# A change to a kernel

A Trainium2 kernel in raw Bass. Each change is traced through the code before it is run; then its result is given, and at the end why.

## The inputs

From the reference program:

~~~python
D_MODEL = 1024
BATCH = 1
SEQ = 256
DEPTH = 2
N_MIXERS = 2
N_SB_LAYERS = (DEPTH + 1) // 2
N_MLA_LAYERS = DEPTH // 2
Q_BLOCK = 128
EPS = 1e-6
SB_HEADS = 16
SB_HEAD_DIM = D_MODEL // SB_HEADS
MLA_HEADS = 16
MLA_Q_LORA = 256
MLA_KV_LORA = 128
MLA_NOPE_DIM = 64
MLA_ROPE_DIM = 32
MLA_V_DIM = 64
ROPE_THETA = 10000.0
D_FF = 2816
FFN_RESIDUAL_WEIGHT = 0.5
N_NORMS_PER_LAYER = 6
N_A_LAYERS = DEPTH // 2
N_B_LAYERS = DEPTH - N_A_LAYERS
M_HEADS = 4
M_DV = D_MODEL // M_HEADS
M_DK = M_DV // 2
M_CHUNK = 64
GATE_CAP = 15.0
M_QK_W = M_HEADS * M_DK
M_V_W = M_HEADS * M_DV
M_IN_COLS = 2 * M_QK_W + 2 * M_V_W + 2 * M_HEADS
M_SPLITS = [M_QK_W, 2 * M_QK_W, 2 * M_QK_W + M_V_W, 2 * M_QK_W + 2 * M_V_W, 2 * M_QK_W + 2 * M_V_W + M_HEADS]
A_HEAD_DIM = 64
A_Q_HEADS = D_MODEL // A_HEAD_DIM
A_KV_HEADS = 4
A_GROUP = A_Q_HEADS // A_KV_HEADS
WINDOW = 128
ROPE_DIM = A_HEAD_DIM // 4
ROPE_THETA_2 = 500000.0
D_FF_2 = 4 * D_MODEL
PLE_DIM = 256
LN_EPS = 1e-5
def setup_inputs(seed=0):
    out = dict(first_inputs(seed))
    for name, value in second_inputs(seed + 1).items():
        if name != "x":
            out[name + "_2"] = value
    return out
def setup_inputs(seed=0):
    import zlib
    import numpy as np
    out = dict(_drawn_inputs(seed))
    spreads = {}
    factors = {'a_b_igate_2': 64.0,
     'a_head_norm_g_2': 36.907,
     'kv_b_2': 8.0,
     'b_b_q_2': 50.167,
     'b_sinks_2': 8.0,
     'b_b_o_2': 4.262,
     'ple_b_gate_2': 8.0}
    for name, (base, spread) in spreads.items():
        noise = np.random.default_rng([zlib.crc32(name.encode()), seed]).standard_normal(out[name].shape)
        drawn = base * np.exp(spread * noise) if base else spread * noise
        out[name] = __import__('jax').numpy.asarray(drawn.astype(out[name].dtype))
    for name, factor in factors.items():
        out[name] = (out[name] * factor).astype(out[name].dtype)
    return out
~~~

## The kernel

This version passes the check below. Parts that the changes do not touch are left out, as marked.

~~~python
from contextlib import ExitStack
import numpy as np
import concourse.bass as bass
from concourse import mybir
F32 = mybir.dt.float32
F32R = mybir.dt.float32r
I32 = mybir.dt.int32
ALU = mybir.AluOpType
ACT = mybir.ActivationFunctionType
AX = mybir.AxisListType
P = 128
S = 256
T = S // P
D = 1024
KD = D // P
BANK = 512
RAW = 2
RING = 4
UNIT = 2048
GW = 256
FF = 2816
FG = FF // GW
FF2 = 4096
MG = FF2 // GW
EPS = 1e-6
LN_EPS = 1e-5
HEADS = 16
# ... lines 28 to 30 left out
NG = 12 * KD + 3
# ... lines 32 to 61 left out
def build(nc, a, out):
    ctx = ExitStack()
    with ctx:
# ... lines 65 to 70 left out
        xT = sb("turned_halves", [P, 2, KD, S], F32R)
        xTh, xTl = xT[:, 0], xT[:, 1]
# ... lines 73 to 107 left out
        acc = ctx.enter_context(nc.psum_tensor("acc", [P, T, D], F32))
        wk = ctx.enter_context(nc.psum_tensor("wk", [P, 4, BANK], F32))
# ... lines 110 to 135 left out
        mix_high = sem("mixed_turned_high")
        mix_kept = sem("mixed_turned_kept")
        turned = sem("turned")
        turned_high = sem("turned_high_ready")
        turned_kept = sem("turned_kept")
# ... lines 141 to 167 left out
        def col_units(w):
            return w.rearrange("(k p) (g n) -> g p k n", p=P, n=GW)
# ... lines 170 to 205 left out
        def ring(tensor, u):
            if tensor is raw:
# ... lines 208 to 236 left out
        def column_half(c):
            return slice(c * BANK, (c + 1) * BANK)
# ... lines 239 to 303 left out
        def sb_out(j, r=slice(0, S)):
            if j < 6:
                return hTh[:, j // 2, j % 2, r], hTl[:, j // 2, j % 2, r]
            return xTh[:, j, r], xTl[:, j, r]
        def sb_rows(n):
            return wk[:, n, :] if n < 2 else acc[:, n % 2, BANK:D]
        def rope(E, order, rows, sin, cos, n, at, tiles=range(T)):
# ... lines 311 to 316 left out
            for t in tiles:
                c = cos[:, t, :].unsqueeze(1).broadcast_to([P, heads, n])
                s_ = sin[:, t, :].unsqueeze(1).broadcast_to([P, heads, n])
                for dst, src, by in ((0, x1, c), (1, x2, s_), (2, x2, c), (3, x1, s_)):
                    last = E.tensor_tensor(prods[dst][:, t], src[:, t], by, ALU.mult)
                    if not (t == tiles[-1] and dst == 3):
                        order.count(last)
            order.link(last)
            for t in tiles:
                last = E.tensor_tensor(x1[:, t], prods[0][:, t], prods[1][:, t], ALU.subtract)
                order.count(last)
                last = E.tensor_tensor(x2[:, t], prods[2][:, t], prods[3][:, t], ALU.add)
# ... lines 329 to 337 left out
        def _(sp):
            def load(u, src, k, n):
                if u == 0:
                    return
                if raw_before[u] is not None:
# ... lines 343 to 348 left out
            def ffn(U, l, f):
                w_in, w_out = ffn_in[l][f], ffn_out[l][f]
                for r in range(FG):
                    gate, up, down = ffn_units(U, r)
                    load(gate, w_in[r], 8, GW)
                    load(up, w_in[FG + r], 8, GW)
# ... lines 355 to 357 left out
            def mlp(U, l):
                for r in range(MG):
                    load(mlp_up_unit(U, r), mlp_up[l][r], 8, GW)
# ... lines 361 to 364 left out
            def quarters(U, w, col=0, halves=2):
                w = quarter_units(w[:, col:col + halves * BANK])
# ... lines 367 to 374 left out
            def columns(U, w, col, n):
                w = col_units(w[:, col:col + n * GW])
                for j in range(n):
                    load(U + j, w[j], 8, GW)
# ... lines 379 to 383 left out
            for s, (name, U, n) in enumerate(plan):
                if name == "ffn":
                    ffn(U, n // 2, n % 2)
                if name == "sb":
# ... lines 388 to 390 left out
                    for j in range(4):
                        load(U + 4 + 2 * j, qk[j], 8, GW)
                        load(U + 5 + 2 * j, qk[4 + j], 8, GW)
# ... lines 394 to 433 left out
        def _(pool):
# ... lines 435 to 451 left out
            for col, theta, width in ((0, 10000.0, ROPE), (16, 500000.0, ROPE2)):
                for j, f in enumerate(inverse_frequencies(theta, width)):
                    ins = nc.gpsimd.memset(inv_freq[:, col + j:col + j + 1], float(f))
# ... lines 455 to 505 left out
                        else:
                            pool.wait_ge(x_ready, T * (s + 1))
                    v = VECTORS[n][0]
                    pool.dma_start(vec[:, n % 3, 0:v.shape[0]], v.partition_broadcast(P)).then_inc(vec_loaded[n % 3], 16)
                    sent[0] += 1
            order = Chain(pool, pool_order)
            sent, used = [0], 0
            for s, (name, U, n) in enumerate(plan):
                vectors(used + 3)
                if name == "mla":
                    mla_stage()
                if name == "mlstm":
                    mlstm_stage(s, used)
                if name == "swa":
                    swa_stage()
                    vectors(used + 5)
                used += VECTORS_USED[name]
        @block.tensor
        def _(pe):
            def wait_unit(u):
                pe.wait_ge(unit_ready, u + 1)
            def product(dst, left, right, first, last):
                (lh, ll), (rh, rl) = left, right
                nc.tensor.matmul(dst, lh, rh, start=first, stop=False)
                nc.tensor.matmul(dst, lh, rl, start=False, stop=False)
                return nc.tensor.matmul(dst, ll, rh, start=False, stop=last)
            fresh, mix_fresh = [None] * T, [None]
            def turn_half(name, c):
                for t in range(T):
                    pe.wait_ge(mixed, MIXED_AT[name] + T * c + t + 1)
                    for k in range(4 * c, 4 * c + 4):
                        at = (k % 2) * S + t * P
                        mm = nc.tensor.transpose(mix_bank(name, k // 2)[:, at:at + P], xn[:, t, k * P:(k + 1) * P],
                                                 ident[:, :])
                        if t == T - 1 and k % 2:
                            mm.then_inc(mix_turned, 1)
            def turn(m, src, ready, t, scaled=False, first_half=None):
                if first_half is None:
                    pe.wait_ge(*ready(t))
                else:
                    pe.wait_ge(x_half, first_half + t + 1)
                for k in range(KD):
                    if first_half is not None and k == KD // 2:
                        pe.wait_ge(*ready(t))
                    dst = wk[:, k // 2, t * S + (k % 2) * P:t * S + (k % 2 + 1) * P]
                    rows = (xn if scaled and t else src)[:, t, k * P:(k + 1) * P]
                    if scaled and t == 0:
                        mm = nc.tensor.matmul(dst, rows, scales[:, :], start=True, stop=True)
                    else:
                        mm = nc.tensor.transpose(dst, rows, ident[:, :])
# ... lines 556 to 568 stand in the diff
                for k in range(KD):
                    mm = product(wk[:, bank, h * S:(h + 1) * S], (wh[:, k, c], wl[:, k, c]),
                                 (xTh[:, k, :], xTl[:, k, :]), k == 0, k == KD - 1)
                return mm
            def group_up(u, bank):
                wait_unit(u)
                half_up(u, 0, bank)
                half_up(u, 1, bank).then_inc(unit_done, 1)
            def joined_half(u, h, bank):
                wh, wl = slot(whi, u, 8), slot(wlo, u, 8)
                c = slice(h * P, (h + 1) * P)
                both = wk[:, bank + h, :]
                for k in range(KD):
                    nc.tensor.matmul(both.rearrange("p (c s) -> p c s", c=2), wh[:, k, c], xT[:, :, k, :], start=k == 0, stop=False,
                                     skip_group_check=True)
                for k in range(KD):
                    mm = nc.tensor.matmul(both[:, 0:S], wl[:, k, c], xTh[:, k, :], start=False, stop=k == KD - 1,
                                          skip_group_check=True)
                return mm
            def group_joined(u, bank):
                wait_unit(u)
                joined_half(u, 0, bank)
# ... lines 591 to 603 stand in the diff
                    if t:
                        turn_second()
                    for j in range(2):
                        if t == 0:
                            if u + j:
                                wait_unit(u + j)
                            else:
                                pe.wait_ge(first_low, 1)
                        mm = part(j, t)
                        if t:
                            mm.then_inc(unit_done, 1)
            def turn_hidden(dst, rows):
                for k in range(2):
                    for t in range(T):
                        mm = nc.tensor.transpose(dst[:, k * S + t * P:k * S + (t + 1) * P], rows(k, t), ident[:, :])
                mm.then_inc(hidden_turned, 1)
            def down_tile(u, b, t, first, last):
                wh, wl = slot(whi, u, 2), slot(wlo, u, 2)
                r = slice(t * P, (t + 1) * P)
                for k, c in ((0, 0), (1, 0), (0, 1), (1, 1)) if last else ((0, 0), (0, 1), (1, 0), (1, 1)):
                    n = slice(c * BANK, (c + 1) * BANK)
                    mm = product(acc[:, t, n], (hTh[:, b, k, r], hTl[:, b, k, r]),
                                 (wh[:, k, n], wl[:, k, n]), first and k == 0, last and k == 1)
                    if last and (k, c) == (1, 0):
                        mm.then_inc(half_result, 1)
                return mm
            def group_down(u, b, first):
                wait_unit(u)
                for t in range(T):
                    mm = down_tile(u, b, t, first, False)
                mm.then_inc(unit_done, 1)
            def last_down(u, hidden, buffers, r, between):
                for t in range(T):
                    for j in range(2):
                        if t == 0:
                            pe.wait_ge(hidden_ready, hidden + j)
                            wait_unit(u + j)
                        mm = down_tile(u + j, (r + j) % buffers, t, False, j == 1)
                        if t == T - 1:
                            mm.then_inc(unit_done, 1)
                            if j == 0:
                                between()
                    if t == 0:
# ... lines 647 to 657 stand in the diff
                    u = U + 2 * c
                    if c == 0 and turn_second is not None:
                        open_rows(u, lambda j, t: row_tile(u + j, dst(t, 0), 4 * j, t, n), turn_second)
                    elif last and c == halves - 1:
                        for t in range(T):
                            for h in range(2):
                                if t == 0:
                                    wait_unit(u + h)
                                mm = row_tile(u + h, dst(t, c), 4 * h, t, n)
                                if t == T - 1:
                                    mm.then_inc(unit_done, 1)
                            if t == 0:
                                mm.then_inc(result, 1)
                    else:
                        for h in range(2):
                            wait_unit(u + h)
                            for t in range(T):
                                mm = row_tile(u + h, dst(t, c), 4 * h, t, n)
                            mm.then_inc(unit_done, 1)
            def out_product(U, name, o):
                mix_fresh[0] = o
                for c in range(2):
                    wait_unit(U + c)
                    if name == "mlstm" and c:
                        pe.wait_ge(ml["den_read"], 2)
                    for t in range(T):
                        mm = row_tile(U + c, acc[:, t, c * BANK:(c + 1) * BANK], 0, t, BANK)
                        if t == T - 1:
                            mm.then_inc(unit_done, 1)
                        if (c, t) == ((1, 0) if name == "mlstm" else (0, 1)):
                            turn_half(name, 1)
                for t in range(T):
                    for c in range(2):
                        if t == 0:
                            wait_unit(U + 2 + c)
                        mm = row_tile(U + 2 + c, acc[:, t, c * BANK:(c + 1) * BANK], 4, t, BANK)
                        if t == T - 1:
                            mm.then_inc(unit_done, 1)
                        elif c == 0:
                            mm.then_inc(half_result, 1)
                    if t == 0:
                        mm.then_inc(result, 1)
            def ffn(U, H, turn_second, between):
                def down(r):
                    pe.wait_ge(hidden_ready, H + r + 1)
                    group_down(ffn_units(U, r + 1)[2], r % 2, r == 0)
                open_rows(U, lambda j, t: group_rows(U + j, t, j * GW), turn_second)
                group_joined(U + 2, 0)
                pe.wait_ge(hidden_made, H + 1)
                turn_hidden(turned_hidden(1, 0), lambda k, t: hid[:, 0, t * GW + k * P:t * GW + (k + 1) * P])
# ... lines 708 to 720 left out
            def mlp(U, H, turn_second, n):
                open_rows(U, lambda j, t: group_rows(U + j, t, j * GW), turn_second)
# ... lines 723 to 725 left out
                for r in range(2):
                    turn_hidden(turned_hidden(2, r), lambda k, t: hid[:, t, r * GW + k * P:r * GW + (k + 1) * P])
# ... lines 728 to 747 left out
            def sb_stage(U, turn_second):
                row_product(U, lambda t, c: acc[:, t, c * BANK:(c + 1) * BANK], turn_second=turn_second)
                def group(n, half):
# ... lines 751 to 754 left out
                    wh, wl = slot(whi, U + 4 + n, 8), slot(wlo, U + 4 + n, 8)
                    c = slice(half * P, (half + 1) * P)
                    for k in range(KD):
                        mm = product(sb_rows(n)[:, half * S:(half + 1) * S], (wh[:, k, c], wl[:, k, c]),
                                     (xTh[:, k, :], xTl[:, k, :]), k == 0, k == KD - 1)
                    if half:
                        mm.then_inc(unit_done, 1)
                def out_tile(u, c, k0, t):
                    wait_unit(u)
                    wh, wl = slot(whi, u, 4), slot(wlo, u, 4)
                    for k in range(4):
                        mm = product(acc[:, t, c * BANK:(c + 1) * BANK], sb_out(k0 + k, slice(t * P, (t + 1) * P)),
                                     (wh[:, k, :], wl[:, k, :]), k0 + k == 0, k0 + k == KD - 1)
# ... lines 768 to 783 left out
                def tails(h):
                    pe.wait_ge(sbs["softplus_ready"], h + 1)
                    z = wk[:, h % 4, :]
                    for half in (sb_high, sb_low):
# ... lines 788 to 790 left out
                        mm = nc.tensor.matmul(z[:, 0:QB], sb_masks[:, 0, :], sp, start=False, stop=half is sb_low,
# ... lines 792 to 844 left out
            def attention(name, sm, scores, between, turn_late=None):
# ... lines 846 to 859 left out
                def values(h):
# ... lines 861 to 867 left out
                    c = slice(n * HD, (n + 1) * HD)
# ... lines 869 to 893 left out
            def mla_stage(U, turn_second):
                def turn_c(t):
                    pe.wait_ge(mla_s["c_rows"], t + 1)
                    for dst, col, width in ((wk[:, 0, t * P:], 0, P), (wk[:, 0, S + t * P:], P, P), (wk[:, 1, t * P:], 2 * P, P),
                                            (wk[0:MLA_W, 1, S + t * P:], 3 * P, MLA_W)):
                        mm = nc.tensor.transpose(dst[:, 0:P], xn[:, t, col:col + width], ident[:, :])
                    mm.then_inc(mla_s["c_turned"], 1)
                def q_tile(u, t, dsts):
                    wait_unit(u)
                    wh, wl = slot(whi, u, 2), slot(wlo, u, 2)
                    r = slice(t * P, (t + 1) * P)
                    for k in range(2):
                        for c, dst in enumerate(dsts):
                            n = slice(c * BANK, (c + 1) * BANK)
                            mm = product(dst, (xTh[:, k, r], xTl[:, k, r]), (wh[:, k, n], wl[:, k, n]), k == 0, k == 1)
# ... lines 909 to 932 left out
                wh, wl = whi[:, u % RING, :], wlo[:, u % RING, :]
                for j in range(PAIRS):
                    f = 2 + j
                    fill_free(mla_s, f)
                    for e in range(2):
                        c = slice((2 * j + e) * P, (2 * j + e + 1) * P)
                        mm = product(wk[:, (f + 2) % 4, e * S:(e + 1) * S], (wh[:, c], wl[:, c]), (xTh[:, 2, :], xTl[:, 2, :]), True, True)
                    mm.then_inc(mla_s["fill_ready"], 1)
                pe.wait_ge(mla_s["rows_kept_v"], 2)
                def v_tile(t):
                    wh, wl = slot(whi, u, HEADS), slot(wlo, u, HEADS)
                    r = slice(t * P, (t + 1) * P)
                    for c in range(2):
                        h = slice(8 * c, 8 * c + 8)
                        mm = product(acc[:, t, c * BANK:(c + 1) * BANK], (xTh[:, 2, r], xTl[:, 2, r]),
                                     (wh[:, h, NOPE:P], wl[:, h, NOPE:P]), True, True)
# ... lines 949 to 974 left out
            def mlstm_stage(U, turn_second, o):
# ... lines 976 to 978 left out
                wh, wl = slot(whi, u, 8), slot(wlo, u, 8)
                for k in range(KD):
                    mm = product(wk[0:8, 0, 0:S], (wh[:, k, 0:8], wl[:, k, 0:8]), (xTh[:, k, :], xTl[:, k, :]), k == 0, k == KD - 1)
# ... lines 982 to 1010 left out
                def outputs(h):
                    pe.wait_ge(ml["weights_ready"], h + 1)
                    w = ml_scores[:, h, :]
                    for rhs, dst in ((lambda t: ml_v[:, t, h * M_DV:(h + 1) * M_DV], lambda t: ml_out(h, t)),
                                     (lambda t: neg_ones[:, 0:1], lambda t: ml_den(h // 2)[:, h % 2, t:t + 1])):
                        nc.tensor.matmul(dst(0), w[:, 0:P], rhs(0), start=True, stop=True)
                        nc.tensor.matmul(dst(1), w[:, P:S], rhs(0), start=True, stop=False)
                        mm = nc.tensor.matmul(dst(1), w[:, S:QB], rhs(1), start=False, stop=True)
# ... lines 1019 to 1085 left out
            def ple_stage(U, n, turn_second):
# ... lines 1087 to 1089 left out
                wh, wl = slot(whi, u, 2), slot(wlo, u, 2)
                for t in range(T):
                    r = slice(t * P, (t + 1) * P)
                    if t:
                        pe.wait_ge(ple_s["biased"], T * n + 1)
                    for c in range(2):
                        for k in range(2):
                            q = slice(c * BANK, (c + 1) * BANK)
                            dst = acc[:, 0, q] if t else wk[:, c, :]
                            mm = product(dst, (hTh[:, 1, k, r], hTl[:, 1, k, r]),
                                         (wh[:, k, q], wl[:, k, q]), k == 0, k == 1)
# ... lines 1101 to 1109 left out
            for s, (name, U, n) in enumerate(plan):
                scaled = name in ("ffn", "sb", "mla")
                def turn_rows(t, m=m, s=s, rows=rows, scaled=scaled):
                    turn(m, x, lambda t: (scales_ready, T * rows + t + 1) if scaled else (x_ready, T * s - 1 + t), t, scaled,
                         None if scaled or STAGES[s - 1] == "ple" else X_HALF_AT[s])
# ... lines 1115 to 1126 left out
                m, rows = m + 1, rows + scaled
# ... lines 1128 to 1147 left out
        def _(act):
# ... lines 1149 to 1175 left out
                halves[0] += 1
                act.wait_ge(squared, sums[0])
                act.wait_ge(half_sum, halves[0])
                A(stat[:, at + 2:at + 3], stat[:, at:at + 1], ACT.Sqrt, scale=scale / D,
                  bias=stat[:, 40 + at:41 + at]).then_inc(std_ready, 1)
            def keep_turned(m, gain, t, pairs=range(KD // 2)):
                r = slice(t * P, (t + 1) * P)
                for b in pairs:
                    act.wait_ge(turned, KD * m + 4 * t + b + 1)
                    if gain is None:
                        A(xTh[:, 2 * b:2 * b + 2, r], wk[:, b, t * S:(t + 1) * S].rearrange("p (k s) -> p k s", k=2),
                          ACT.Copy).then_inc(turned_high, 1)
                    else:
                        for k in (2 * b, 2 * b + 1):
                            ins = A(xTh[:, k, r], wk[:, b, t * S + (k % 2) * P:t * S + (k % 2 + 1) * P], ACT.Copy,
                                    scale=gain[:, k:k + 1])
                        ins.then_inc(turned_high, 1)
            def keep_mixed(name, o, pairs):
                for b in pairs:
                    act.wait_ge(mix_turned, KD // 2 * o + b + 1)
                    A(xTh[:, 2 * b:2 * b + 2, :].rearrange("p k s -> p (k s)"), mix_bank(name, b),
                      ACT.Copy).then_inc(mix_high, 1)
            def enter_first(m, gain):
                act.wait_ge(x_loaded[0], 16)
                root_mean_square(x[:, 0, :], 0, 4)
                act.wait_ge(first_landed, 16)
                A(slot(whi, 0, 8)[:, 0:4, :], slot(raw, 0, 8)[:, 0:4, :], ACT.Copy).then_inc(first_high, 1)
                act.wait_ge(gains_kept, 1)
                keep_turned(m, gain, 0, range(2))
                act.wait_ge(landed[0], 16)
                A(slot(whi, 0, 8)[:, 4:8, :], slot(raw, 0, 8)[:, 4:8, :], ACT.Copy).then_inc(high_ready, 1)
                next_unit[0] = 1
                keep_turned(m, gain, 0, range(2, KD // 2))
                split_to(2)
                act.wait_ge(x_loaded[1], 16)
                root_mean_square(x[:, 1, :], 1, 5)
                keep_turned(m, gain, 1)
                split_to(3)
            def leave_rms(s, half, U, m, gain, scaled):
                act.preload_act_table_set("sqrt_and_others")
                def result_square(t):
                    square_halves(t, acc[:, t, :], (half_done(s, U, t), whole_done(s, U, t)), t, 4.0 if half else 1.0)
                def row_square(t):
                    square_halves(t, x[:, t, :], ((x_half, X_HALF_AT[s] + t + 1), (x_ready, T * s - 1 + t)), 4 + t, 1.0)
                result_square(0)
                if scaled:
                    row_square(0)
                else:
                    keep_turned(m, gain, 0)
# ... lines 1225 to 1233 stand in the diff
                for t in range(T):
                    act.wait_ge(var_ready, T * norms + t + 1)
                    A(stat[:, 2 + t:3 + t], stat[:, 11 + 2 * t:12 + 2 * t], ACT.Sqrt,
                      bias=eps[:, 2:3]).then_inc(dev_ready, 1)
                    if t == 0:
                        keep_turned(m, None, 0)
                        split_to(U + 3)
                keep_turned(m, None, 1)
            def leave_ple(n, U, m):
                act.preload_act_table_set("sigmoid_and_others")
                for t in range(T):
                    act.wait_ge(ple_s["biased"], T * n + t + 1)
                    A(xn[:, t, :], xn[:, t, :], ACT.Sigmoid).then_inc(ple_s["gate"], 1)
                    if t == 0:
                        split_to(U + 2)
                if U < TOTAL:
                    keep_turned(m, None, 0)
                    split_to(U + 3)
                    keep_turned(m, None, 1)
            def hidden_step(h, back, bank, source, buffer, func, unit, splits, sums):
                act.wait_ge(unit_done, unit + 1)
                if sums:
                    split(splits[0])
                if h - back + 1 > 0:
                    act.wait_ge(hidden_ready, h - back + 1)
                if sums:
                    act.wait_ge(summed, sums)
                    A(hid[:, buffer, :], source, func).then_inc(act_ready, 1)
                else:
                    A(hid[:, buffer, :], wk[:, bank, :], func).then_inc(act_ready, 1)
                    split(splits[0])
                if len(splits) == 3:
                    split(splits[1])
                act.wait_ge(hidden_made, h + 1)
                A(hTh[:, buffer].rearrange("p k s -> p (k s)"), hid[:, buffer, :], ACT.Copy).then_inc(hidden_high, 1)
                split(splits[-1])
            def open_hidden(U, H, F, func, r):
                split(U + 3)
                act.wait_ge(unit_done, U + 2)
                if H:
                    act.wait_ge(hidden_ready, H)
                if r == 1:
                    A(hid[:, 0, :].rearrange("p (t n) -> p t n", t=T), acc[:, :, 0:GW], func).then_inc(act_ready, 1)
                else:
                    for t in range(T):
                        A(hid[:, t, :], acc[:, t, 0:BANK], func).then_inc(act_ready, 1)
                if r == 1:
                    split(U + 4)
                for j in range(r):
                    act.wait_ge(hidden_turned, F + j + 1)
# ... lines 1284 to 1306 left out
            def sb_stage(U):
# ... lines 1308 to 1316 left out
                def weights(h):
                    act.wait_ge(sbs["logits_ready"], h + 1)
                    if h >= 4:
                        act.wait_ge(sbs["out_ready"], h - 3)
                    A(sb_a[:, h % 4, :], wk[:, h % 4, 0:QB], ACT.Exp).then_inc(sbs["weights_ready"], 1)
# ... lines 1322 to 1325 left out
                for p in range(PAIRS + 3):
# ... lines 1327 to 1329 left out
                    if 1 <= p <= PAIRS:
                        weights(2 * p - 2)
                        weights(2 * p - 1)
# ... lines 1333 to 1341 left out
            def keep_fills(sm, fills, first, dst, width, shift=0):
                for f in fills:
                    if f % 2 == 0:
                        act.wait_ge(sm["fill_ready"], f - first + 1)
                        j = f - fills[0]
                        A(dst[0:width, 2 * j:2 * j + 2, :], wk[0:width, (f + shift) % 4, :].rearrange(
                            "p (e s) -> p e s", e=2), ACT.Copy).then_inc(sm["fill_a"], 1)
            def attention(name, o, sm, sink):
# ... lines 1350 to 1355 left out
                for h in range(HEADS):
                    act.wait_ge(sm["max_ready"], h + 1)
                    for t, c in ((0, slice(0, P)), (1, slice(P, QB))):
# ... lines 1359 to 1368 left out
                    if sink and h in (8, HEADS - 1):
                        c = slice(0, HEADS) if h == 8 else slice(HEADS, 2 * HEADS)
# ... lines 1371 to 1373 left out
            def mla_stage(U, o):
# ... lines 1375 to 1383 left out
                def keep_c(t):
                    r = slice(t * P, (t + 1) * P)
                    act.wait_ge(mla_s["c_turned"], t + 1)
                    for k, src in enumerate((wk[:, 0, t * P:(t + 1) * P], wk[:, 0, S + t * P:S + (t + 1) * P], wk[:, 1, r])):
                        ins = A(xTh[:, k, r], src, ACT.Copy, scale=gain_cols[:, 96 + k:97 + k])
# ... lines 1389 to 1447 left out
            act.dma_start(gain_rows[0:12 * KD, :], g.rearrange("l n (k p) -> (l n k) p", p=P)).then_inc(gains_loaded, 16)
            act.dma_start(gain_rows[12 * KD:12 * KD + 2, :],
                          a["mla_q_norm"].rearrange("l (k p) -> (l k) p", p=P)).then_inc(gains_loaded, 16)
            act.dma_start(gain_rows[12 * KD + 2:NG, :], a["mla_kv_norm"]).then_inc(gains_loaded, 16)
# ... lines 1452 to 1454 left out
            for s, (name, U, n) in enumerate(plan + [(None, TOTAL, 0)]):
                scaled = name in ("ffn", "sb", "mla")
                gain = None
                if scaled:
                    col = {"ffn": (6 * (n // 2) + 4 * (n % 2)), "sb": 2, "mla": 8}[name] * KD
                    gain = gain_cols[:, col:col + KD]
                if before is None:
                    enter_first(m, gain)
                if before in ("ffn", "sb", "mla"):
# ... lines 1464 to 1466 left out
                    leave_rms(s, before == "ffn", U, m, gain, scaled)
# ... lines 1468 to 1490 left out
                if name in ("mla", "mlstm", "swa"):
                    keep_mixed(name, outs, range(2, KD // 2))
# ... lines 1493 to 1495 left out
        def _(dve):
# ... lines 1497 to 1506 left out
            def keep_turned(m, gain, t, pairs=range(KD // 2)):
                r = slice(t * P, (t + 1) * P)
                for b in pairs:
                    dve.wait_ge(turned_high, KD * m + 4 * t + b + 1)
                    if gain is None:
                        V.tensor_tensor(xTl[:, 2 * b:2 * b + 2, r], wk[:, b, t * S:(t + 1) * S].rearrange("p (k s) -> p k s", k=2),
                                        xTh[:, 2 * b:2 * b + 2, r].bitcast(F32), ALU.subtract).then_inc(turned_kept, 1)
                    else:
                        for k in (2 * b, 2 * b + 1):
                            ins = V.scalar_tensor_tensor(xTl[:, k, r], wk[:, b, t * S + (k % 2) * P:t * S + (k % 2 + 1) * P],
                                                         gain[:, k:k + 1], xTh[:, k, r].bitcast(F32),
                                                         ALU.mult, ALU.subtract)
                        ins.then_inc(turned_kept, 1)
            def keep_mixed(name, o, pairs):
                for b in pairs:
                    dve.wait_ge(mix_high, KD // 2 * o + b + 1)
                    V.tensor_tensor(xTl[:, 2 * b:2 * b + 2, :].rearrange("p k s -> p (k s)"), mix_bank(name, b),
                                    xTh[:, 2 * b:2 * b + 2, :].rearrange("p k s -> p (k s)").bitcast(F32),
                                    ALU.subtract).then_inc(mix_kept, 1)
# ... lines 1526 to 1543 left out
            def enter_first(m, gain):
                def first_half(c, after, done):
                    k = slice(4 * c, 4 * c + 4)
                    dve.wait_ge(after, 1)
                    V.tensor_tensor(slot(wlo, 0, 8)[:, k, :], slot(raw, 0, 8)[:, k, :], slot(whi, 0, 8)[:, k, :].bitcast(F32),
                                    ALU.subtract).then_inc(done, 1)
                dve.wait_ge(ident_ready, 1)
                scale_rows(0)
                gains()
                first_half(0, first_high, first_low)
                dve.wait_ge(gains_kept, 1)
                keep_turned(m, gain, 0, range(2))
                positions()
                first_half(1, high_ready, unit_ready)
                next_unit[0] = 1
                keep_turned(m, gain, 0, range(2, KD // 2))
                split_to(2)
                scale_rows(1)
                keep_turned(m, gain, 1)
                positions_turned()
                split_to(3)
            def mean_first(at, scale):
                means[0] += 1
                dve.wait_ge(half_squared, means[0])
                V.tensor_scalar(stat[:, 40 + at:41 + at], stat[:, 34 + at:35 + at], scale / D, scale * EPS,
                                ALU.mult, ALU.add).then_inc(half_sum, 1)
            def leave_rms(s, U, nv, m, gain, scaled, ahead):
                dve.wait_ge(vec_loaded[nv % 3], 16 * (nv // 3 + 1))
                def weighted(t):
                    for c, done in enumerate((half_done, whole_done)):
                        n = column_half(c)
                        dve.wait_ge(*done(s, U, t))
                        if c == 0:
                            mean_first(t, 4.0 if STAGES[s - 1] == "ffn" else 1.0)
                        else:
                            dve.wait_ge(squared, stds[0] + 1)
                        chain.count(V.tensor_tensor(xn[:, t, n], acc[:, t, n], vec[:, nv % 3, n], ALU.mult))
                def add(t):
                    for c, ready in enumerate((x_half, x_ready)):
                        n = column_half(c)
                        V.scalar_tensor_tensor(x[:, t, n], xn[:, t, n], stat[:, 8 + t:9 + t], x[:, t, n],
                                               ALU.mult, ALU.add).then_inc(ready, 1)
                    if scaled:
                        mean_first(4 + t, 1.0)
                def inverse(t):
                    wait_std()
                    chain.link(V.reciprocal(stat[:, 8 + t:9 + t], stat[:, 2 + t:3 + t]))
                weighted(0)
                inverse(0)
                add(0)
                if scaled:
                    scale_rows(0)
                else:
                    keep_turned(m, gain, 0)
# ... lines 1598 to 1606 stand in the diff
            def add_halves(dst, bank):
                return V.tensor_reduce(dst.rearrange("p (h s) -> p h s", h=2), joined(bank), AX.X, ALU.add)
            def keep_hidden(h, buffer, z):
                dve.wait_ge(act_ready, h + 1)
                V.tensor_tensor(hid[:, buffer, :], hid[:, buffer, :], z, ALU.mult).then_inc(hidden_made, 1)
            def low_hidden(h, buffer):
                dve.wait_ge(hidden_high, h + 1)
                V.tensor_tensor(hTl[:, buffer].rearrange("p k s -> p (k s)"), hid[:, buffer, :],
                                hTh[:, buffer].rearrange("p k s -> p (k s)").bitcast(F32),
                                ALU.subtract).then_inc(hidden_ready, 1)
            def open_hidden(U, H, r):
                split(U + 3)
                dve.wait_ge(unit_done, U + 2)
                if r == 1:
                    dve.wait_ge(act_ready, H + 1)
                    e = hid[:, 0, :].rearrange("p (t n) -> p t n", t=T)
                    V.tensor_tensor(e, e, acc[:, :, GW:2 * GW], ALU.mult).then_inc(hidden_made, 1)
                else:
                    for t in range(T):
                        dve.wait_ge(act_ready, H + t + 1)
                        V.tensor_tensor(hid[:, t, :], hid[:, t, :], acc[:, t, 0:BANK], ALU.mult).then_inc(hidden_made, 1)
                if r == 1:
                    split(U + 4)
                for j in range(r):
                    dve.wait_ge(hidden_high, H + j + 1)
                    V.tensor_tensor(hTl[:, j].rearrange("p k s -> p (k s)"), turned_hidden(r, j),
                                    hTh[:, j].rearrange("p k s -> p (k s)").bitcast(F32),
                                    ALU.subtract).then_inc(hidden_ready, 1)
                if r == 2:
                    split(U + 4)
                split(U + 5)
            def ffn(U, H):
                open_hidden(U, H, 1)
                for r in range(1, FG):
                    gate, up, _ = ffn_units(U, r)
                    dve.wait_ge(unit_done, gate + 1)
                    add_halves(hid[:, r % 2, :], 0).then_inc(summed, 1)
                    split(gate + 4)
                    dve.wait_ge(unit_done, up + 1)
                    if r < FG - 1:
                        chain.link(add_halves(whole, 2))
                        keep_hidden(H + r, r % 2, whole)
                        split(gate + 5)
                        low_hidden(H + r, r % 2)
                        split(gate + 6)
                    else:
                        keep_hidden(H + r, r % 2, wk[:, 2, :])
                        low_hidden(H + r, r % 2)
                        split(gate + 5)
# ... lines 1656 to 1725 left out
            def keep_fills(sm, fills, first, dst, width, shift=0):
                for f in fills:
                    if f % 2:
                        dve.wait_ge(sm["fill_ready"], f - first + 1)
                        j = f - fills[0]
                        V.tensor_copy(dst[0:width, 2 * j:2 * j + 2, :], wk[0:width, (f + shift) % 4, :].rearrange(
                            "p (e s) -> p e s", e=2)).then_inc(sm["fill_v"], 1)
            def attention(name, o, U, sm, scale, bias, sink, after_two):
# ... lines 1734 to 1762 left out
                def sink_terms(c):
                    n = slice(HEADS * c, HEADS * c + HEADS)
# ... lines 1765 to 1769 left out
                def outputs(c):
                    dve.wait_ge(sm["out_ready"], 8 * c + 8)
                    n = slice(HEADS * c, HEADS * c + HEADS)
# ... lines 1773 to 1798 left out
            def mla_stage(U, outs):
# ... lines 1800 to 1811 left out
                def lows(t):
                    r = slice(t * P, (t + 1) * P)
                    for k, src in enumerate((wk[:, 0, t * P:(t + 1) * P], wk[:, 0, S + t * P:S + (t + 1) * P], wk[:, 1, r])):
                        if k != 1:
                            dve.wait_ge(mla_s["c_high"], 2 * t + 1 + k // 2)
                        V.scalar_tensor_tensor(xTl[:, k, r], src, gain_cols[:, 96 + k:97 + k], xTh[:, k, r].bitcast(F32),
# ... lines 1818 to 1844 left out
            def mlstm_stage(U, outs):
# ... lines 1846 to 1878 left out
                def keep_v(c):
                    dve.wait_ge(unit_done, U + 11 + 2 * c)
                    n = slice(c * BANK, (c + 1) * BANK)
# ... lines 1882 to 1884 left out
                def normalize(p):
# ... lines 1886 to 1901 left out
                    for j in js:
                        h, t = j // T, j % T
                        c = slice(h * M_DV, (h + 1) * M_DV)
# ... lines 1905 to 1907 left out
                    n = slice(4 * p, 4 * p + 4)
                    chain.link(V.reciprocal(ml_rs[:, n], ml_half[:, n]))
                    chain.link(V.tensor_tensor(ml_scale[:, n], ml_rs[:, n], ml_inv[:, n], ALU.mult))
                    for t in range(T):
                        for h in (2 * p, 2 * p + 1):
                            c, j = slice(h * M_DV, (h + 1) * M_DV), T * h + t
# ... lines 1914 to 1935 left out
            def swa_stage(U, outs, nv):
# ... lines 1937 to 1945 left out
                def keep_rows(c):
                    dve.wait_ge(unit_done, U + 4 + 2 * c)
                    n = slice(c * BANK, (c + 1) * BANK)
# ... lines 1949 to 1966 left out
            def leave_norm(s, U, norms, nv, bias, m):
                for n in (nv, nv + 1):
                    dve.wait_ge(vec_loaded[n % 3], 16 * (n // 3 + 1))
                def add(t, c):
                    dve.wait_ge(*(half_done, whole_done)[c](s, U, t))
                    n = column_half(c)
                    return V.scalar_tensor_tensor(x[:, t, n], x[:, t, n], ALPHA if bias is None else 1.0, acc[:, t, n],
# ... lines 1974 to 1995 left out
                keep_turned(m, None, 0)
# ... lines 1997 to 2002 left out
                keep_turned(m, None, 1)
# ... lines 2004 to 2008 left out
            def leave_ple(s, U, n, nv, m):
# ... lines 2010 to 2030 left out
                if U == TOTAL:
                    dve.wait_ge(ple_s["gate"], T * n + 2)
                    for c, done in enumerate((half_ready, x_ready)):
                        q = slice(c * BANK, (c + 1) * BANK)
# ... lines 2035 to 2042 left out
                if U < TOTAL:
                    keep_turned(m, None, 0)
# ... lines 2045 to 2047 left out
                if U < TOTAL:
                    keep_turned(m, None, 1)
# ... lines 2050 to 2056 left out
            def angles():
                dve.wait_ge(gains_kept, 2)
                dve.wait_ge(freq_ready, 24)
                for col, t, f, n in ((0, 0, 0, 16), (16, 1, 0, 16), (32, 2, 16, 8), (40, 3, 16, 8)):
                    chain.link(V.tensor_scalar(angle[:, col:col + n], inv_freq[:, f:f + n], pos[:, t:t + 1], None, ALU.mult))
# ... lines 2062 to 2075 left out
            for s, (name, U, n) in enumerate(plan + [(None, TOTAL, 0)]):
                scaled = name in ("ffn", "sb", "mla")
                gain = None
                if scaled:
                    col = {"ffn": (6 * (n // 2) + 4 * (n % 2)), "sb": 2, "mla": 8}[name] * KD
                    gain = gain_cols[:, col:col + KD]
                if before is None:
                    enter_first(m, gain)
                if before in ("ffn", "sb", "mla"):
                    leave_rms(s, U, nv, m, gain, scaled, 2 if name == "mla" else 3)
# ... lines 2086 to 2109 left out
                if name in ("mla", "mlstm", "swa"):
                    keep_mixed(name, outs, range(2, KD // 2))
# ... lines 2112 to 2128 left out
~~~

## The check

Each version is built for the chip and then run in the instruction-level simulator with its race detector on. The run must end, and the outputs must be finite and agree with the reference within bounds. A version can fail by a data race, a semaphore race, a deadlock, NaN or inf, wrong values, a read of memory that it has not written, or a refusal by the build. The simulator fills memory that was never written with NaN and refuses most reads of bytes that still belong to an earlier tile. The race detector takes semaphore waits and drains, with what follows from them, as order. Queue order serves between TensorE's matmuls and transposes, except in the row-tile case below; on another engine it does not order a compute instruction's write after an earlier compute instruction's read, whatever the distance. It also counts as data races, when nothing orders them, two engines on one PSUM bank and 32-partition quadrant, reads included; two matmuls from different row tiles of one tiling mode into one bank and quadrant; and two Pool instructions in which different Q7 cores both read or both write the same 16 partitions, the cores being counted from each operand's start partition. A wait on an engine's compute instruction covers its earlier compute instructions. Most reads of SBUF or PSUM bytes last written under another tensor's name are refused, padding included.

## Change 1, to the kernel above

~~~diff
--- before.py
+++ after.py
@@ -556,13 +556,24 @@
                     if k % 2:
                         mm.then_inc(turned, 1)
                 fresh[t] = m
-            def wait_turned(k, t):
-                if fresh[t] is not None and k % 2 == 0:
-                    pe.wait_ge(turned_kept, KD * fresh[t] + 4 * t + k // 2 + 1)
-                if mix_fresh[0] is not None and k % 2 == 0:
-                    pe.wait_ge(mix_kept, KD // 2 * mix_fresh[0] + k // 2 + 1)
-                if k >= KD - 2:
+            def wait_turned(b, t, of_rows):
+                if fresh[t] is not None:
+                    pe.wait_ge(of_rows, KD * fresh[t] + 4 * t + b + 1)
+                if mix_fresh[0] is not None:
+                    pe.wait_ge(mix_kept, KD // 2 * mix_fresh[0] + b + 1)
+            def pair_rows(dst, b, t, weights, k0):
+                r = slice(t * P, (t + 1) * P)
+                wait_turned(b, t, turned_high)
+                for k in (2 * b, 2 * b + 1):
+                    wh, wl = weights(k - k0)
+                    nc.tensor.matmul(dst, xTh[:, k, r], wh, start=k == 0, stop=False)
+                    nc.tensor.matmul(dst, xTh[:, k, r], wl, start=False, stop=False)
+                wait_turned(b, t, turned_kept)
+                for k in (2 * b, 2 * b + 1):
+                    mm = nc.tensor.matmul(dst, xTl[:, k, r], weights(k - k0)[0], start=False, stop=k == KD - 1)
+                if b == KD // 2 - 1:
                     fresh[t] = mix_fresh[0] = None
+                return mm
             def half_up(u, h, bank):
                 wh, wl = slot(whi, u, 8), slot(wlo, u, 8)
                 c = slice(h * P, (h + 1) * P)
@@ -591,13 +602,10 @@
                 joined_half(u, 1, bank).then_inc(unit_done, 1)
             def group_rows(u, t, col):
                 wh, wl = slot(whi, u, 8), slot(wlo, u, 8)
-                r = slice(t * P, (t + 1) * P)
-                for k in range(KD):
-                    if u == 0 and t == 0 and k == 4:
+                for b in range(KD // 2):
+                    if u == 0 and t == 0 and b == 2:
                         wait_unit(0)
-                    wait_turned(k, t)
-                    mm = product(acc[:, t, col:col + GW], (xTh[:, k, r], xTl[:, k, r]),
-                                 (wh[:, k, :], wl[:, k, :]), k == 0, k == KD - 1)
+                    mm = pair_rows(acc[:, t, col:col + GW], b, t, lambda k: (wh[:, k, :], wl[:, k, :]), 0)
                 return mm
             def open_rows(u, part, turn_second):
                 for t in range(T):
@@ -647,11 +655,8 @@
                         mm.then_inc(result, 1)
             def row_tile(u, dst, k0, t, n):
                 wh, wl = slot(whi, u, 4), slot(wlo, u, 4)
-                r = slice(t * P, (t + 1) * P)
-                for k in range(4):
-                    wait_turned(k0 + k, t)
-                    mm = product(dst, (xTh[:, k0 + k, r], xTl[:, k0 + k, r]), (wh[:, k, 0:n], wl[:, k, 0:n]),
-                                 k0 + k == 0, k0 + k == KD - 1)
+                for b in (k0 // 2, k0 // 2 + 1):
+                    mm = pair_rows(dst, b, t, lambda k: (wh[:, k, 0:n], wl[:, k, 0:n]), k0)
                 return mm
             def row_product(U, dst, halves=2, n=BANK, last=False, turn_second=None):
                 for c in range(halves):
@@ -1225,9 +1230,8 @@
                 result_square(1)
                 if scaled:
                     keep_turned(m, gain, 0)
+                    row_square(1)
                 split_to(U + 3)
-                if scaled:
-                    row_square(1)
                 keep_turned(m, gain, 1)
             def leave_norm(norms, U, m):
                 act.preload_act_table_set("sqrt_and_others")
@@ -1598,9 +1602,10 @@
                 weighted(1)
                 inverse(1)
                 if scaled:
-                    keep_turned(m, gain, 0)
+                    keep_turned(m, gain, 0, range(2))
                 add(1)
                 if scaled:
+                    keep_turned(m, gain, 0, range(2, KD // 2))
                     scale_rows(1)
                 keep_turned(m, gain, 1)
                 split_to(U + ahead)
~~~

### Trace

1. The diff, hunk by hunk.
 - `wait_turned(b, t, of_rows)` takes a pair and a semaphore. `pair_rows` does four high matmuls after `turned_high`, then two low ones after `turned_kept`.
 - `group_rows` loops over four pairs into `acc[:, t, col:col+GW]`. `wait_unit(0)` moves to b == 2.
 - `row_tile` does two pairs from `k0 // 2`.
 - ACT `leave_rms` puts `row_square(1)` before `split_to(U + 3)`.
 - DVE `leave_rms` splits `keep_turned(m, gain, 0)` around `add(1)`: pairs 0 and 1 before, pairs 2 and 3 after.

2. Semaphore counts. ACT's `keep_turned` waits `turned >= KD*m + 4*t + b + 1` and increments `turned_high` once per pair.
 - For m = 0, t = 0 the values are 1 to 4; for t = 1 they are 5 to 8; m = 1 starts at 9.
 - PE's new wait is `KD * fresh[t] + 4 * t + b + 1`, so b = 0, t = 0 needs 1 and b = 3, t = 1 needs 8.
 - With a gain, the increment sits on the second ACTIVATE of the pair, and a wait on it covers the first. The printed increments of `turned_high` are all on ACT, in count order. The counts agree.

3. Who writes the bytes? `xTh[:, k, r]` for both k of the pair is written before that pair's `turned_high`. `xTl` is read only after `turned_kept`, which DVE increments after the subtraction. ACT writing pair 1 while PE reads pair 0 touches other k columns. DVE and PE both reading `xTh` is no conflict.

4. Accumulation flags. For a full row the order is k = 0: high·wh with `start=True`, high·wl; k = 1: the same two with start False; then low 0 and low 1.
 - The last pair gives `stop=True` at k = 7 only. In `row_tile` with k0 = 4, b is 2 and 3, `weights(k - 4)` indexes 0 to 3, and no start recurs.
 - The Trainium skill's PSUM page says that a second `first_mm` in a bank and quadrant clears the bits of an open group. In `group_rows`, j = 0 (columns 0 to 255) and j = 1 (256 to 511) share a bank, but j = 0 runs all eight k before j = 1 starts.
 - All six products per pair are the three terms of `product` for two k's; only their order changes. Values hold.

5. Clearing of `fresh`. It now happens after the last pair's second wait. In `open_rows` with row tiles, t = 0, j = 0 covers b 0 and 1, and j = 1 covers b 2 and 3 and then clears. In `out_product`, c = 0 and c = 1 wait `mix_kept` for b 0 and 1 at each tile, and U+2, t = 0 waits for b 2 and 3 and then clears. Later tiles rely on waits already passed on PE. `mix_kept` is waited in the first phase as well, so mixed rows do not start early.

6. Does the turn of tile 1 hit banks still being read? Bank b of `wk` holds tile 0 in columns 0 to 255 and tile 1 in 256 to 511. `turn_second()` runs at the start of t = 1, after both parts of t = 0. By then PE has waited `turned_kept` for b = 0 to 3, so ACT and DVE have left those banks. `group_joined` on bank 0 likewise follows the t = 1 waits.

7. Does an earlier start on `acc` meet a reader? Tile 0 is banks 0 and 1 of `acc`; tile 1 is banks 2 and 3.
 - In scaled `leave_rms`, PE's turn waits `scales_ready` for that tile. DVE increments it after `weighted(t)` and `add(t)`, and ACT's `result_square(t)` precedes its `row_square(t)` and the std used. All reads of that tile are covered.
 - Unscaled, `x_ready` for tile t follows DVE's `add(t)`, and ACT's `result_square` of that tile feeds the reciprocal before it. `leave_norm` reads `acc` in `add`, before the norm and its `x_ready`.
 - After `ple`, tile 1's product lies in `acc[:, 0, q]`, so DVE's read of it must precede the next stage's first write. On the printed lines PE now reaches that write through `x_ready`, `wait_unit` and ACT's `turned_high`, no longer through DVE's `turned_kept` of pair 0. The DVE lines that read that product are left out, so their place before `x_ready` or the unit split cannot be settled. This point stays open.

8. First unit. For u = 0, `first_low` precedes pairs 0 and 1 on k 0 to 3. It follows DVE's `first_half(0)`, which waited `first_high`, so `whi` and `wlo` of k 0 to 3 exist. At b == 2 `wait_unit(0)` comes before any read of k = 4. DVE reaches `first_half(1)` after keeping pairs 0 and 1, which need PE's turn of tile 0 and ACT's highs, not the second half of unit 0. No cycle.

9. ACT and DVE order in `leave_rms`, scaled. ACT: `result_square(1)`, `keep_turned` of tile 0, `row_square(1)`, `split_to`. DVE: `inverse(1)`, pairs 0 and 1, `add(1)`, pairs 2 and 3, `scale_rows(1)`.
 - DVE's pair waits need ACT's highs, which come before `row_square(1)`.
 - `add(1)` increments `x_half` and `x_ready`, then `mean_first(5)` waits `half_squared`, which ACT's `row_square(1)` gives after `x_half`. ACT then waits `half_sum`, which DVE gives next. Each side advances.
 - Could ACT's delayed split starve PE of units U and U+1 for t = 0? DVE's own `split_to(U + ahead)` stands after `keep_turned` of tile 1 before and after the change, so those units were already ready.
 - The order of squares stays result 0, row 0, result 1, row 1, so `means` and `stds` agree.

10. Same-engine hazards on DVE. `add(1)` reads `stat[:, 9]` after the linked reciprocal in `inverse(1)`. `scale_rows(1)` follows ACT's std, which followed `x_ready`, so `x[:, 1]` and the reading of `xn[:, 1]` are complete. `add(1)` touches tile 1; PE's scaled turn of tile 0 reads `x[:, 0]`.

11. Weighing. No deadlock, wrong value or unwritten read appears. The riskiest new access is the first write into `acc` on `turned_high` alone. For the printed stages `scales_ready` or `x_ready`, waited in `turn`, closes it; only the stage after `ple` remains uncertain, where a data race would be the failure. On the printed lines a pass is the forecast.

Verdict before the run: it passes the check (chance of passing: 62 in 100).

### Result

The version passed the check. It also gave the right result on a Trainium2 chip.

## Why change 1 passed

A near version failed with a data race:

~~~text
PsumBankConflict: PSUM bank conflict (core 0): PE WRITE(acc) and the earlier DVE READ(acc) both use PSUM bank 0, partitions 0-31, and nothing orders them: the earlier instruction is DVE instruction #608 and engine PE is only synchronized with DVE instructions through #607.
Prior Instruction I-13540 : DVE TensorTensor wait:S[mixed_turned_high]>=1 out=[dt.float32r@turned_halves_set+2048:[[4096, 128], [1, 512]]] in=[dt.float32@acc_set:[[2048, 128], [1, 512]], dt.float32@turned_halves_set:[[4096, 128], [1, 512]]] op=AluOpType.subtract  update:S[mixed_turned_kept]++1
[cut]
~~~

From that version to this one:

~~~diff
--- before.py
+++ after.py
@@ -557,17 +557,17 @@
                         mm.then_inc(turned, 1)
                 fresh[t] = m
-            def wait_turned(b, t, of_rows, of_mix):
+            def wait_turned(b, t, of_rows):
                 if fresh[t] is not None:
                     pe.wait_ge(of_rows, KD * fresh[t] + 4 * t + b + 1)
                 if mix_fresh[0] is not None:
-                    pe.wait_ge(of_mix, KD // 2 * mix_fresh[0] + b + 1)
+                    pe.wait_ge(mix_kept, KD // 2 * mix_fresh[0] + b + 1)
             def pair_rows(dst, b, t, weights, k0):
                 r = slice(t * P, (t + 1) * P)
-                wait_turned(b, t, turned_high, mix_high)
+                wait_turned(b, t, turned_high)
                 for k in (2 * b, 2 * b + 1):
                     wh, wl = weights(k - k0)
                     nc.tensor.matmul(dst, xTh[:, k, r], wh, start=k == 0, stop=False)
                     nc.tensor.matmul(dst, xTh[:, k, r], wl, start=False, stop=False)
-                wait_turned(b, t, turned_kept, mix_kept)
+                wait_turned(b, t, turned_kept)
                 for k in (2 * b, 2 * b + 1):
                     mm = nc.tensor.matmul(dst, xTl[:, k, r], weights(k - k0)[0], start=False, stop=k == KD - 1)
~~~

For rows turned by `turn`, the change lets PE begin a pair's four high matmuls on ACT's signal and hold back only the two low ones for DVE. A place where that could break is a product whose destination bank is also the bank the mixed rows were turned into. The near message shows that case: DVE's subtract in `keep_mixed` reads `acc` in bank 0 (`[[2048, 128], [1, 512]]`), waits `mixed_turned_high` at 1 and increments `mixed_turned_kept`. In `out_product`, `row_tile` writes `acc[:, t, c * BANK:(c + 1) * BANK]`, and for t = 0, c = 0 that is the same bank.

The near version's first wait took `of_mix`, passed as `mix_high`, which only ACT raises. DVE's read was then unordered with PE's first write; the message says PE is synchronized only through #607, the read being #608.

Here both calls of `wait_turned` wait `mix_kept` while `mix_fresh[0]` is set, and it is raised by that very subtract, so the first write follows it. The row path may use `turned_high` because the turned rows lie in `wk`, while the printed products of that path, in `group_rows` and in `row_product` as `sb_stage` calls it, go to `acc`.

The rule comes from the message, and the Trainium skill's PSUM page agrees: two engines on one bank and quadrant collide, reads included.

The trace in hindsight. The forecast was right. Step 5 holds the deciding fact, "`mix_kept` is waited in the first phase as well", but uses it for mixed rows starting early and never names the bank it protects. Step 7 looks for readers of `acc` and omits `keep_mixed`, the reader that raced in the near version; step 11 accordingly names only `scales_ready` or `x_ready` as closing the write on `turned_high`. That is an omission, not a false number. Step 7's doubt about the stage after `ple` rests on left-out lines; the pass shows the checker found no race there, without showing which line orders it. Step 9's split order also leans partly on left-out lines.

To carry over. When a matmul's wait is moved from the last reader's semaphore to an earlier engine's, check whether the destination PSUM bank is one that the later engine still reads, not only whether the operand is written.
